# A change to a kernel

A Trainium2 kernel in Tile. Each change is traced through the code before it is run; then its result is given, and at the end why.

## The inputs

From the reference program:

~~~python
D_MODEL = 2048
BATCH = 1
SEQ = 256
DEPTH = 1
DEC_BATCH = 8
DEC_SEQ = 8
PAST_LEN = 2048
PAGE_SIZE = 128
D_MIX = D_MODEL
D_A = D_MIX // 2
A_HEADS = 8
A_EXPAND = 128
A_VDIM = D_A // A_HEADS
FORGET_DIM = A_HEADS * A_EXPAND
C_CONV = D_MIX - D_A
CONV_W = 31
CHUNK = 64
D_FF = 5632
MEM_LEN = 256
XA_HEADS = 4
XA_HDIM = 128
XA_DIM = XA_HEADS * XA_HDIM
D_IN = 2 * FORGET_DIM + 2 * D_A + 2 * C_CONV
EPS = 1e-6
FFN_RES = 0.5
kernel_name = 'hymba_hgrn2_conformer_macaron_step'
_drawn_inputs = setup_inputs
def setup_inputs(seed: int = 0) -> dict:
    key = jax.random.key(seed)
    ks = iter(jax.random.split(key, 48))
    def nrm(shape, scale):
        return scale * jax.random.normal(next(ks), shape, jnp.float32)
    def gain(shape):
        return 1.0 + nrm(shape, 0.05)
    return {
        'x_prompt': nrm((BATCH, SEQ, D_MODEL), 1.0),
        'x_sample': nrm((DEC_BATCH, DEC_SEQ, D_MODEL), 1.0),
        'mem_prompt': nrm((BATCH, MEM_LEN, D_MODEL), 1.0),
        'state_hgrn': nrm((DEPTH, DEC_BATCH, A_HEADS, A_EXPAND, A_VDIM), 0.1),
        'state_conv': nrm((DEPTH, DEC_BATCH, CONV_W - 1, C_CONV), 0.5),
        'cache_mem_k': nrm((DEPTH, DEC_BATCH, MEM_LEN, XA_HEADS, XA_HDIM), 1.0),
        'cache_mem_v': nrm((DEPTH, DEC_BATCH, MEM_LEN, XA_HEADS, XA_HDIM), 1.0),
        'norm_ffn1': gain((DEPTH, D_MODEL)),
        'ffn1_w_gate': nrm((DEPTH, D_MODEL, D_FF), D_MODEL ** -0.5),
        'ffn1_w_up': nrm((DEPTH, D_MODEL, D_FF), D_MODEL ** -0.5),
        'ffn1_w_down': nrm((DEPTH, D_FF, D_MODEL), D_FF ** -0.5),
        'norm_mix': gain((DEPTH, D_MODEL)),
        'w_in': nrm((DEPTH, D_MODEL, D_IN), D_MODEL ** -0.5),
        'hgrn_lb': nrm((DEPTH + 1, FORGET_DIM), 0.5),
        'hgrn_gnorm': gain((DEPTH, A_VDIM)),
        'conv_w': nrm((DEPTH, CONV_W, C_CONV), CONV_W ** -0.5),
        'conv_b': nrm((DEPTH, C_CONV), 0.02),
        'conv_ln_g': gain((DEPTH, C_CONV)),
        'conv_ln_b': nrm((DEPTH, C_CONV), 0.02),
        'w_out': nrm((DEPTH, D_MIX, D_MODEL), D_MIX ** -0.5),
        'norm_xattn': gain((DEPTH, D_MODEL)),
        'norm_mem': gain((DEPTH, D_MODEL)),
        'xattn_wq': nrm((DEPTH, D_MODEL, XA_DIM), D_MODEL ** -0.5),
        'xattn_wk': nrm((DEPTH, D_MODEL, XA_DIM), D_MODEL ** -0.5),
        'xattn_wv': nrm((DEPTH, D_MODEL, XA_DIM), D_MODEL ** -0.5),
        'xattn_wo': nrm((DEPTH, XA_DIM, D_MODEL), XA_DIM ** -0.5),
        'norm_ffn2': gain((DEPTH, D_MODEL)),
        'ffn2_w_gate': nrm((DEPTH, D_MODEL, D_FF), D_MODEL ** -0.5),
        'ffn2_w_up': nrm((DEPTH, D_MODEL, D_FF), D_MODEL ** -0.5),
        'ffn2_w_down': nrm((DEPTH, D_FF, D_MODEL), D_FF ** -0.5),
        'norm_final': gain((D_MODEL,)),
    }
def setup_inputs(seed=0):
    import zlib
    import numpy as np
    out = dict(_drawn_inputs(seed))
    spreads = {}
    factors = {'hgrn_gnorm': 3.158,
     'conv_b': 3.677,
     'conv_ln_b': 7.799,
     'norm_xattn': 8.0,
     'norm_ffn2': 3.359}
    for name, (base, spread) in spreads.items():
        noise = np.random.default_rng([zlib.crc32(name.encode()), seed]).standard_normal(out[name].shape)
        drawn = base * np.exp(spread * noise) if base else spread * noise
        out[name] = __import__('jax').numpy.asarray(drawn.astype(out[name].dtype))
    for name, factor in factors.items():
        out[name] = (out[name] * factor).astype(out[name].dtype)
    return out
~~~

## The kernel

This version passes the check below. Parts that the changes do not touch are left out, as marked.

~~~python
import dataclasses
import numpy as np
import concourse.bacc as bacc
import concourse.bass as bass
import concourse.tile as tile
from concourse import bass_utils, mybir
F32 = mybir.dt.float32
F32R = mybir.dt.float32r
U8 = mybir.dt.uint8
AF = mybir.ActivationFunctionType
ALU = mybir.AluOpType
AX = mybir.AxisListType
P = 128
DM = 2048
KT = DM // P
FF = 5632
FT = FF // P
NP = 256
NS = 64
T = NP + NS
NSEQ = 8
TS = 8
NH = 8
NC = 8
TAPS = 31
PAD = TAPS - 1
USEQ = PAD + TS
UW = PAD + NP + NSEQ * USEQ
XH = 4
MEM = 256
EPS = 1e-6
PARTS = [8, 8, 8, 8, 8, 4]
LEVELS = [(0, T), (1, T), (2, T), (4, T), (8, NP), (16, NP), (32, NP)]
V_NORM = {"ffn1": 0, "mix": 16, "xattn": 32, "mem": 48, "ffn2": 64, "final": 80}
V_LB = 96
V_GN = 112
V_CB = 113
V_LG = 121
V_LBIAS = 129
V_CW = 137
V_TOT = V_CW + TAPS * NC
G_TOT = 2 * 3 * FT + 8 + 48 + 16 + 4 + 4
def mixer_order():
    order = [("c", 0), ("c", 1)]
    for h in range(NH):
        order.append(("h", h))
        if h + 2 < NC:
            order.append(("c", h + 2))
    return order
def restride(ap, offset, dims):
    base = ap.ap
    return dataclasses.replace(ap, offset=ap.offset + offset, ap=[list(base[0])] + [list(d) for d in dims])
def hymba(tc, A, O):
    nc = tc.nc
    count = [0]
    def tl(pool, shape, dt, tag, bufs):
        count[0] += 1
        return pool.tile(shape, dt, tag=tag, name=f"{tag}_{count[0]}", bufs=bufs)
    def after(ins, first):
        tc.add_manual_dep(
            ins.ins,
            first.ins.name,
            mybir.DependencyInfo(mybir.DependencyClass.NoSync, mybir.DependencyReason.DATA),
            reason="accumulation",
        )
    with (
        tc.tile_pool(name="const", bufs=1) as cp,
        tc.tile_pool(name="main", bufs=1) as mp,
        tc.tile_pool(name="psum", bufs=1, space=bass.MemoryType.PSUM) as pp,
    ):
        def phase(name):
            return tc.tile_pool(name=name, bufs=1, reuse_waits="tile")
        def acc():
            return tl(pp, [P, 512], F32, "acc", 4)
        def sm():
            return tl(pp, [P, 512], F32, "sm", 4)
        vec = cp.tile([P, V_TOT], F32, name="vec")
        xs = [cp.tile([P, T], F32, name=f"x{k}") for k in range(KT)]
        ones = cp.tile([P, P], F32, name="ones")
        ident = cp.tile([P, P], F32, name="ident")
        eps = cp.tile([P, 1], F32, name="eps")
        msk = cp.tile([P, len(LEVELS), T], U8, name="msk")
        vmask = cp.tile([P, NSEQ], F32, name="vmask")
        at = [cp.tile([P, T], F32, name=f"at{i}") for i in range(2)]
        lb = cp.tile([P, NH], F32, name="lb")
        oml = cp.tile([P, NH], F32, name="oml")
        noml = cp.tile([P, NH], F32, name="noml")
        kT = cp.tile([P, XH, MEM], F32, name="kT")
        vM = cp.tile([P, 2, 512], F32, name="vM")
        def norm(name, k):
            c = V_NORM[name] + k
            return vec[:, c : c + 1]
        def split(hi, lo, src):
            nc.scalar.copy(hi, src)
            nc.vector.tensor_tensor(lo, src, hi.bitcast(F32), ALU.subtract)
        def pair(tag, w=T):
            return (tl(mp, [P, w], F32R, tag + "h", 16), tl(mp, [P, w], F32R, tag + "l", 16))
        fetched = [0]
        units = []
        upos = [0]
        def fetch():
            with tc.high_priority():
                raw = tl(mp, [P, 1024], F32, "raw", 3)
                g, u = divmod(fetched[0], 2)
                nc.sync.dma_start(raw, A["w"][g, :, u * 1024 : (u + 1) * 1024])
                hi = tl(mp, [P, 1024], F32R, "whi", 4)
                lo = tl(mp, [P, 1024], F32R, "wlo", 4)
                split(hi, lo, raw)
                units.append((hi, lo))
            fetched[0] += 1
        def unit():
            while fetched[0] < 2 * G_TOT and fetched[0] < upos[0] + 4:
                fetch()
            u = units[upos[0]]
            units[upos[0]] = None
            upos[0] += 1
            return u
        queues = []
        def pump():
            for q in queues:
                for _ in range(q["rate"]):
                    while q["jobs"]:
                        try:
                            next(q["jobs"][0])
                            break
                        except StopIteration:
                            q["jobs"].pop(0)
        def drain():
            while any(q["jobs"] for q in queues):
                pump()
            queues.clear()
        mms = [0]
        pace = [4]
        def tick(n):
            mms[0] += n
            if mms[0] >= pace[0]:
                mms[0] -= pace[0]
                pump()
        def mm3(out, w, kk, xh, xl, first, last):
            hi = w[0][:, kk * P : (kk + 1) * P]
            lo = w[1][:, kk * P : (kk + 1) * P]
            nc.tensor.matmul(out, hi, xh, start=first, stop=False)
            nc.tensor.matmul(out, hi, xl, start=False, stop=False)
            nc.tensor.matmul(out, lo, xh, start=False, stop=last)
            tick(1)
        def strip(xg, ps):
            for half in range(2):
                w = unit()
                for kk in range(8):
                    k = half * 8 + kk
                    mm3(ps, w, kk, *xg[k], k == 0, k == KT - 1)
        def root(r, ps, n):
            nc.scalar.activation(r, ps, AF.Ln, bias=eps, scale=1.0 / n)
            nc.scalar.activation(r, r, AF.Exp, scale=-0.5)
        class Stat:
            def __init__(self):
                self.total = tl(mp, [P, T], F32, "ssq", 1)
                self.n = 0
            def add(self, x):
                if self.n == 0:
                    nc.scalar.activation(self.total, x, AF.Square)
                else:
                    s = tl(mp, [P, T], F32, "sq", 2)
                    nc.scalar.activation(s, x, AF.Square)
                    if self.n < KT - 1:
                        nc.gpsimd.tensor_tensor(self.total, self.total, s, ALU.add)
                    else:
                        self.last = s
                self.n += 1
            def rstd(self):
                ps = sm()
                nc.tensor.matmul(ps[:, :T], ones, self.total, start=True, stop=False)
                nc.tensor.matmul(ps[:, :T], ones, self.last, start=False, stop=True)
                r = tl(mp, [P, T], F32, "r", 1)
                root(r, ps[:, :T], DM)
                return r
        def scaled_split(k, name):
            h, l = pair("xg")
            nc.scalar.activation(h, xs[k], AF.Copy, scale=norm(name, k))
            nc.vector.scalar_tensor_tensor(l, xs[k], norm(name, k), h.bitcast(F32), ALU.mult, ALU.subtract)
            return h, l
        def ffn(pool, xg, r, done):
            for pi, np_ in enumerate(PARTS):
                last_part = pi == len(PARTS) - 1
                hs = []
                for _ in range(np_):
                    pg = acc()
                    strip(xg, pg[:, :T])
                    t = tl(pool, [P, T], F32, "fa", 2)
                    nc.vector.tensor_tensor(t, pg[:, :T], r, ALU.mult)
                    nc.scalar.activation(t, t, AF.Silu)
                    nc.vector.tensor_tensor(t, t, r, ALU.mult)
                    pu = acc()
                    strip(xg, pu[:, :T])
                    hp = pair("h")
                    h = tl(pool, [P, T], F32, "fb", 2)
                    nc.vector.tensor_tensor(h, pu[:, :T], t, ALU.mult)
                    split(*hp, h)
                    hs.append(hp)
                w = None
                for n in range(KT):
                    if n * np_ % 8 == 0:
                        w = unit()
                    ps = acc()
                    for kk in range(np_):
                        mm3(ps[:, :T], w, n * np_ % 8 + kk, *hs[kk], kk == 0, kk == np_ - 1)
                    nc.vector.scalar_tensor_tensor(xs[n], ps[:, :T], 0.5, xs[n], ALU.mult, ALU.add)
                    if last_part:
                        done(n)
        nc.sync.dma_start(vec, A["vec"])
        for k in range(4):
            nc.sync.dma_start(xs[k], A["x"][k])
        fetch()
        for k in range(4, KT):
            nc.sync.dma_start(xs[k], A["x"][k])
        nc.gpsimd.memset(ones, 1.0)
        nc.gpsimd.memset(eps, EPS)
        with phase("ffn1") as fp:
            xg = [scaled_split(k, "ffn1") for k in range(KT)]
            stat = Stat()
            for k in range(KT):
                stat.add(xs[k])
            r = stat.rstd()
            nc.sync.dma_start(ident, A["ident"])
            nc.sync.dma_start(vmask, A["vmask"])
            for i0 in range(0, len(LEVELS), 3):
                i1 = min(i0 + 3, len(LEVELS))
                t = tl(fp, [P, 3, T], F32, "t4k", 2)
                nc.sync.dma_start(t[:, : i1 - i0], A["msk"][:, i0:i1, :])
                nc.vector.tensor_copy(msk[:, i0:i1, :], t[:, : i1 - i0])
            nc.gpsimd.memset(at[0], 0.0)
            nc.gpsimd.memset(at[1], 0.0)
            l0 = vec[:, V_LB : V_LB + NH]
            l1 = vec[:, V_LB + NH : V_LB + 2 * NH]
            lmax = cp.tile([P, NH], F32, name="lmax")
            le0 = cp.tile([P, NH], F32, name="le0")
            le1 = cp.tile([P, NH], F32, name="le1")
# ... lines 238 to 248 left out
            for g in range(4):
                m = tl(fp, [P, 1024], F32, "t4k", 2)
                nc.sync.dma_start(m, A["mem"][:, g, :])
                if g == 0:
                    nc.scalar.activation(mtot, m, AF.Square)
                else:
                    nc.scalar.activation(m, m, AF.Square)
                    nc.gpsimd.tensor_tensor(mtot, mtot, m, ALU.add)
            nc.gpsimd.tensor_tensor(mtot[:, :512], mtot[:, :512], mtot[:, 512:], ALU.add)
            nc.gpsimd.tensor_tensor(mtot[:, :MEM], mtot[:, :MEM], mtot[:, MEM:512], ALU.add)
            ps = sm()
            nc.tensor.matmul(ps[:, :MEM], ones, mtot[:, :MEM], start=True, stop=True)
            rmem = cp.tile([P, MEM], F32, name="rmem")
            root(rmem, ps[:, :MEM], DM)
            stat1 = Stat()
            ffn(fp, xg, r, lambda n: stat1.add(xs[n]))
        with phase("mixer") as wk:
            def tmp(tag, bufs=2, w=T):
                return tl(wk, [P, w], F32, tag, bufs)
            def mem_proj():
                pv = [acc() for _ in range(2)]
                for k in range(KT):
                    if k % 4 == 0:
                        m = tl(wk, [P, 4, MEM], F32, "t4", 4)
                        nc.sync.dma_start(m.rearrange("p a b -> p (a b)"), A["mem"][:, k // 4, :])
                    mx = m[:, k % 4, :]
                    nc.vector.scalar_tensor_tensor(mx, mx, norm("mem", k), rmem, ALU.mult, ALU.mult)
                    mh, ml = pair("h", MEM)
                    split(mh, ml, mx)
                    if k % 2 == 0:
                        w = unit()
                    b = slice(k % 2 * 512, k % 2 * 512 + 512)
                    for mt in range(2):
                        a = slice(mt * P, (mt + 1) * P)
                        nc.tensor.matmul(pv[mt], mh[:, a], w[0][:, b], start=k == 0, stop=False)
                        nc.tensor.matmul(pv[mt], mh[:, a], w[1][:, b], start=False, stop=False)
                        nc.tensor.matmul(pv[mt], ml[:, a], w[0][:, b], start=False, stop=k == KT - 1)
                        tick(2)
                return pv
            r = stat1.rstd()
            pv = mem_proj()
            for mt in range(2):
                nc.scalar.copy(vM[:, mt, :], pv[mt])
            nc.sync.dma_start(O["mv"], vM)
            xg = []
            for k in range(KT):
                t = tmp("gt")
                nc.vector.scalar_tensor_tensor(t, xs[k], norm("mix", k), r, ALU.mult, ALU.mult)
                hp = pair("xg")
                split(*hp, t)
                xg.append(hp)
            dws = [None] * NC
            csum = []
            oc = [None] * KT
# ... lines 303 to 321 left out
            def conv_taps(c, u, us):
# ... lines 323 to 325 left out
                for j in range(TAPS):
                    cw = vec[:, V_CW + j * NC + c : V_CW + j * NC + c + 1]
                    if j == 0:
                        nc.vector.tensor_scalar(dw[:, :NP], u[:, :NP], cw, cb, ALU.mult, ALU.add)
                        nc.vector.tensor_scalar(ds, us[:, :, :TS], cw, cb, ALU.mult, ALU.add)
                    else:
                        nc.vector.scalar_tensor_tensor(dw[:, :NP], u[:, j : j + NP], cw, dw[:, :NP], ALU.mult, ALU.add)
                        nc.vector.scalar_tensor_tensor(ds, us[:, :, j : j + TS], cw, ds, ALU.mult, ALU.add)
                    yield
                dws[c] = dw
                if c == 0:
                    csum.append(tmp("csum", 1))
                    nc.gpsimd.tensor_copy(csum[0], dw)
                else:
                    nc.gpsimd.tensor_tensor(csum[0], csum[0], dw, ALU.add)
            def conv_norm():
                ps = sm()
                nc.tensor.matmul(ps[:, :T], ones, csum[0], start=True, stop=True)
                mu = tmp("mu", 1)
                nc.scalar.mul(mu, ps[:, :T], 1.0 / (NC * P))
                vs = tmp("csum", 1)
                yield
                for c in range(NC):
                    nc.vector.tensor_tensor(dws[c], dws[c], mu, ALU.subtract)
                    if c == 0:
                        nc.scalar.activation(vs, dws[c], AF.Square)
                    else:
                        s = tl(mp, [P, T], F32, "sq", 2)
                        nc.scalar.activation(s, dws[c], AF.Square)
                        nc.gpsimd.tensor_tensor(vs, vs, s, ALU.add)
                    yield
                ps = sm()
                nc.tensor.matmul(ps[:, :T], ones, vs, start=True, stop=True)
                rs = tmp("mu", 1)
                root(rs, ps[:, :T], NC * P)
                yield
                for c in range(NC):
                    nc.vector.tensor_tensor(dws[c], dws[c], rs, ALU.mult)
                    nc.scalar.activation(
                        dws[c],
                        dws[c],
                        AF.Silu,
                        bias=vec[:, V_LBIAS + c : V_LBIAS + c + 1],
                        scale=vec[:, V_LG + c : V_LG + c + 1],
                    )
                    oc[NH + c] = pair("h")
                    split(*oc[NH + c], dws[c])
                    yield
            def head_in(h):
                s0 = tl(wk, [P, NSEQ, P], F32, "t4", 4)
                nc.sync.dma_start(s0, A["s0"][h])
                pf = acc()
                strip(xg, pf[:, :T])
                f = tmp("f")
                nc.scalar.activation(f, pf[:, :T], AF.Sigmoid)
                qk = tl(wk, [P, 2 * T], F32, "qk", 2)
                q, k = qk[:, :T], qk[:, T:]
                nc.gpsimd.tensor_scalar(k, f, noml[:, h : h + 1], oml[:, h : h + 1], ALU.mult, ALU.add)
                nc.gpsimd.tensor_scalar(f, f, oml[:, h : h + 1], lb[:, h : h + 1], ALU.mult, ALU.add)
                pq = acc()
                strip(xg, pq[:, :T])
                sg = tmp("sg", 2)
                nc.scalar.activation(sg, pq[:, :T], AF.Sigmoid)
                nc.vector.tensor_tensor(q, pq[:, :T], sg, ALU.mult)
                pi = acc()
                strip(xg, pi[:, :T])
                vT = tmp("vT")
                nc.scalar.copy(vT, pi[:, :T])
                pg = acc()
                strip(xg, pg[:, :T])
                gt = tmp("gt")
                nc.scalar.activation(gt, pg[:, :T], AF.Sigmoid)
                nc.vector.scalar_tensor_tensor(gt, pg[:, :T], vec[:, V_GN : V_GN + 1], gt, ALU.mult, ALU.mult)
                return s0, f, qk, vT, gt
            def to_tokens(src, tag, bufs):
                ps = sm()
                for b, t0 in enumerate((0, P, T - P)):
                    nc.tensor.transpose(ps[:, b * P : (b + 1) * P], src[:, t0 : t0 + P], ident)
                out = tl(wk, [P, 3, P], F32, tag, bufs)
                nc.scalar.copy(out.rearrange("p a b -> p (a b)"), ps[:, : 3 * P])
                return out
            def head(h, s0, f, qk, vT, gt):
                q, k = qk[:, :T], qk[:, T:]
                a = at[h % 2]
                fall = tmp("fall", 2)
                fp = f
                foff = 0
                vt = None
                for i, (H, w) in enumerate(LEVELS):
                    g = sm()
                    for b in range(2):
                        s = slice(b * P, (b + 1) * P)
                        nc.tensor.matmul(g[:, s], k[:, s], q[:, s], start=True, stop=True)
                    if w == T:
                        nc.tensor.matmul(g[:, NP:T], k[:, T - P :], q[:, NP:], start=True, stop=True)
                    if H == 0:
                        nc.vector.tensor_tensor(q, q, f, ALU.mult)
                    else:
                        nb = w // (2 * H)
                        dst = restride(qk, H, [[T - H, 2], [2 * H, nb], [1, H]])
                        mul = restride(fp, 0, [[1, 2], [2, nb], [0, H]])
                        nc.vector.tensor_tensor(dst, dst, mul, ALU.mult)
                        nf = fall[:, foff : foff + nb]
                        nc.vector.tensor_tensor(nf, restride(fp, 0, [[2, nb]]), restride(fp, 1, [[2, nb]]), ALU.mult)
                        if H == 4:
                            f8 = foff + NP // 8
                        fp = nf
                        foff += nb
                    nc.vector.copy_predicated(a[:, :w], msk[:, i, :w], g[:, :w])
                    if i == 1:
                        vt = to_tokens(vT, "vt", 2)
                    yield
                f64 = foff - NP // 64
                ket = to_tokens(k, "ket", 1)
                up = slice(64, P)
                vm = tl(wk, [P, NSEQ, P], F32, "t4", 4)
                nc.gpsimd.tensor_tensor(
                    vm[up],
                    vt[up, 2:3, :].to_broadcast([64, NSEQ, P]),
                    vmask[up].unsqueeze(2).to_broadcast([64, NSEQ, P]),
                    ALU.mult,
                )
                yield
                po = sm()
                first = nc.tensor.matmul(po[:, :P], vt[:, 0, :], a[:, :P], start=True, stop=False, skip_group_check=True)
                def more(*args):
                    after(nc.tensor.matmul(*args, start=False, stop=True, skip_group_check=True), first)
                more(po[:, P:NP], vt[:, 1, :], a[:, P:NP])
                more(po[:, NP:T], vt[:, 2, :], a[:, NP:])
                for i in range(NSEQ):
                    s = slice(NP + i * TS, NP + (i + 1) * TS)
                    more(po[:, s], s0[:, i, :], q[:, s])
                yield
                nc.gpsimd.tensor_tensor(
                    s0, s0, fall[:, f8 : f8 + NSEQ].unsqueeze(2).to_broadcast([P, NSEQ, P]), ALU.mult
                )
                pu = [sm(), sm()]
                st = tl(wk, [P, 4, P], F32, "st", 1)
                for c in range(4):
                    rows = slice((c % 2) * 64, (c % 2) * 64 + 64)
                    cs = slice(c // 2 * P, (c // 2 + 1) * P)
                    nc.tensor.matmul(pu[c % 2][:, cs], ket[rows, c // 2, :], vt[rows, c // 2, :], start=True, stop=True)
                yield
                for c in range(4):
                    cs = slice(c // 2 * P, (c // 2 + 1) * P)
# ... lines 471 to 485 left out
                for b in range(2):
# ... lines 487 to 493 left out
                    )
                    so = s0[:, 4 * b : 4 * b + 4, :].rearrange("p a b -> p (a b)")
                    nc.vector.tensor_tensor(so, so, ps, ALU.add)
                nc.sync.dma_start(O["ss"][h], s0)
                ps = sm()
                nc.tensor.matmul(ps[:, :T], ones, o2, start=True, stop=True)
                root(o2, ps[:, :T], P)
                yield
                nc.vector.tensor_tensor(o2, po[:, :T], o2, ALU.mult)
                nc.vector.tensor_tensor(o2, o2, gt, ALU.mult)
                oc[h] = pair("h")
                split(*oc[h], o2)
            hq = {"rate": 1, "jobs": []}
            cq = {"rate": 2, "jobs": []}
            queues.extend([hq, cq])
            for kind, i in mixer_order():
                if kind == "c":
                    cq["jobs"].append(conv_taps(i, *conv_in(i)))
                    if i == NC - 1:
                        cq["jobs"].append(conv_norm())
                else:
                    hq["jobs"].append(head(i, *head_in(i)))
            pv = mem_proj()
            drain()
            kM = tl(wk, [P, 2, 512], F32, "t4", 4)
            for mt in range(2):
                nc.scalar.copy(kM[:, mt, :], pv[mt])
            nc.sync.dma_start(O["mk"], kM)
            for h in range(XH):
                ps = sm()
                for mt in range(2):
                    s = slice(mt * P, (mt + 1) * P)
                    nc.tensor.transpose(ps[:, s], kM[:, mt, h * P : (h + 1) * P], ident)
                nc.scalar.copy(kT[:, h, :], ps[:, :MEM])
            stat = Stat()
            xn = []
            for n in range(KT):
                ps = acc()
                for half in range(2):
                    w = unit()
                    for kk in range(8):
                        src = oc[kk + (0 if half else NH)]
                        mm3(ps[:, :T], w, kk, *src, half == 0 and kk == 0, half == 1 and kk == 7)
                nc.vector.tensor_tensor(xs[n], ps[:, :T], xs[n], ALU.add)
                xn.append(scaled_split(n, "xattn"))
                stat.add(xs[n])
            xg = xn
        with phase("xattn") as ap:
            scale = float(128.0**-0.5)
            r = stat.rstd()
            qs = []
            qms = []
            os_ = []
            pm = ap.tile([P, 1024], F32, name="pm")
            nc.gpsimd.memset(pm, 0.0)
            for h in range(XH):
                qm = ap.tile([P, NSEQ, 32], F32, name=f"qm{h}")
                nc.gpsimd.memset(qm, 0.0)
                qms.append(qm)
            kv = {}
            def load_kv(name, j):
                for g in range(4):
                    t = tl(ap, [P, 1024], F32, "kv", 8)
                    nc.sync.dma_start(t, A[name][j, g])
                    kv[name, j, g] = t
            def exps(ps, out, n, sums):
                mx = tl(ap, [P, n], F32, f"mx{n}", 2)
                nc.vector.tensor_reduce(mx, ps, AX.X, ALU.max)
                nc.vector.tensor_scalar(mx, mx, -scale, None, ALU.mult)
                for j in range(n):
                    nc.scalar.activation(
                        out[:, j, :], ps[:, j, :], AF.Exp, bias=mx[:, j : j + 1], scale=scale, accum_out=sums[:, j : j + 1]
                    )
                nc.vector.reciprocal(sums, sums)
            def qstrip(h):
                ps = acc()
                strip(xg, ps[:, :T])
                q = tl(ap, [P, T], F32, "q", XH)
                nc.vector.tensor_tensor(q, ps[:, :T], r, ALU.mult)
                nc.gpsimd.tensor_copy(
                    restride(qms[h].rearrange("p a b -> p (a b)"), 0, [[128, 2], [40, 4], [1, TS]]),
                    restride(q, NP, [[32, 2], [TS, 4], [1, TS]]),
                )
                qs.append(q)
                os_.append(pair("h"))
            def attend(h):
                ps = sm()
# ... lines 581 to 670 left out
            stat = Stat()
            xg = []
            for n in range(KT):
                if n % 2 == 0:
                    w = unit()
                ps = acc()
                for kk in range(XH):
                    mm3(ps[:, :T], w, n % 2 * 4 + kk, *os_[kk], kk == 0, kk == XH - 1)
                nc.vector.tensor_tensor(xs[n], ps[:, :T], xs[n], ALU.add)
                xg.append(scaled_split(n, "ffn2"))
                stat.add(xs[n])
        with phase("ffn2") as fp:
            r = stat.rstd()
            stat1 = Stat()
            def last(n):
                stat1.add(xs[n])
                nc.scalar.activation(xs[n], xs[n], AF.Copy, scale=norm("final", n))
            ffn(fp, xg, r, last)
            r = stat1.rstd()
            for k in range(KT):
                eng = nc.gpsimd if k % 3 == 2 else nc.vector
                eng.tensor_tensor(xs[k], xs[k], r, ALU.mult)
                nc.sync.dma_start(O["y"][k], xs[k])
def strips(w):
    k, n = w.shape
    a = w.reshape(k // P, P, n // P, P).transpose(2, 1, 0, 3)
    return a.reshape(n // P, P, k)
def downs(w):
    out = []
    f0 = 0
    for np_ in PARTS:
        a = w[f0 * P : (f0 + np_) * P].reshape(np_, P, KT, P).transpose(2, 1, 0, 3)
        g = 16 // np_
        a = a.reshape(KT // g, g, P, np_ * P).transpose(0, 2, 1, 3)
        out.append(a.reshape(KT // g, P, 2048))
        f0 += np_
    return out
def ffn_groups(w_gate, w_up, w_down):
    g, u, d = strips(w_gate), strips(w_up), downs(w_down)
    out = []
    f0 = 0
    for pi, np_ in enumerate(PARTS):
        for j in range(f0, f0 + np_):
            out += [g[j : j + 1], u[j : j + 1]]
        out.append(d[pi])
        f0 += np_
    return out
def pack(i):
    f = {k: np.asarray(v) for k, v in i.items()}
    groups = ffn_groups(f["ffn1_w_gate"][0], f["ffn1_w_up"][0], f["ffn1_w_down"][0])
    def rows(w):
        return w.reshape(4, 4, P, 512).transpose(0, 2, 1, 3).reshape(4, P, 2048)
    groups.append(rows(f["xattn_wv"][0]))
    win = strips(f["w_in"][0])
    for kind, j in mixer_order():
        cols = (32 + j, 40 + j) if kind == "c" else (8 + j, j, 16 + j, 24 + j)
        groups += [win[c : c + 1] for c in cols]
    groups.append(rows(f["xattn_wk"][0]))
    wout = strips(f["w_out"][0])
    groups.append(np.concatenate([wout[:, :, 1024:], wout[:, :, :1024]], axis=2))
    groups.append(strips(f["xattn_wq"][0]))
    wo = strips(f["xattn_wo"][0])
    groups.append(wo.reshape(4, 4, P, 512).transpose(0, 2, 1, 3).reshape(4, P, 2048))
    groups += ffn_groups(f["ffn2_w_gate"][0], f["ffn2_w_up"][0], f["ffn2_w_down"][0])
    w = np.concatenate(groups, axis=0)
    x = np.concatenate([f["x_prompt"][0], f["x_sample"].reshape(NS, DM)], axis=0)
    x = np.ascontiguousarray(x.T).reshape(KT, P, T)
    mem = np.ascontiguousarray(f["mem_prompt"][0].T.reshape(KT, P, MEM).transpose(1, 0, 2)).reshape(P, 4, 1024)
    def cols(v):
        return v.reshape(-1, P).T
    vec = np.concatenate(
        [cols(f[n]) for n in ("norm_ffn1", "norm_mix", "norm_xattn", "norm_mem", "norm_ffn2", "norm_final")]
        + [cols(f[n]) for n in ("hgrn_lb", "hgrn_gnorm", "conv_b", "conv_ln_g", "conv_ln_b")]
        + [cols(f["conv_w"])],
        axis=1,
    )
    s0 = np.ascontiguousarray(f["state_hgrn"][0].transpose(1, 2, 0, 3))
    buf = np.zeros((NC, P, NSEQ, USEQ), np.float32)
    buf[:, :, :, :PAD] = f["state_conv"][0].reshape(NSEQ, PAD, NC, P).transpose(2, 3, 0, 1)
    ck = f["cache_mem_k"][0].reshape(4, 2, MEM, 2, 2, P).transpose(3, 0, 5, 1, 4, 2)
# ... lines 751 to 766 left out
    vmask = np.zeros((P, NSEQ), np.float32)
    for j in range(NSEQ):
        vmask[64 + j * TS : 64 + (j + 1) * TS, j] = 1.0
    return {
        "w": w,
        "x": x,
        "mem": mem,
        "vec": np.ascontiguousarray(vec),
        "s0": s0,
        "conv": buf.reshape(NC, P, NSEQ * USEQ),
        "ck": np.ascontiguousarray(ck).reshape(2, 4, P, 1024),
        "cv": np.ascontiguousarray(cv).reshape(2, 4, P, 1024),
        "ident": np.eye(P, dtype=np.float32),
        "msk": msk,
        "vmask": vmask,
    }
OUTS = {
    "y": (KT, P, T),
    "sp": (NH, P, P),
    "ss": (NH, P, NSEQ, P),
    "conv": (NC, P, PAD + NSEQ * USEQ),
    "mk": (P, 2, XH * P),
    "mv": (P, 2, XH * P),
}
def kernel(**inputs):
    arrays = {"in_" + k: v for k, v in pack(inputs).items()}
    nc = bacc.Bacc("TRN2", target_bir_lowering=False, num_devices=1, dynamic_dma_scratch_size=1024)
    A = {
        k[3:]: nc.dram_tensor(k, v.shape, mybir.dt.from_np(v.dtype), kind="ExternalInput").ap()
        for k, v in arrays.items()
    }
    O = {k: nc.dram_tensor("out_" + k, s, F32, kind="ExternalOutput").ap() for k, s in OUTS.items()}
    with tile.TileContext(nc) as tc:
        hymba(tc, A, O)
    res = bass_utils.run_bass_kernel_spmd(nc, [arrays], core_ids=[0]).results[0]
    got = {k: np.asarray(res["out_" + k]) for k in OUTS}
    y = got["y"].reshape(DM, T).T
    conv = got["conv"]
    cs = conv[:, :, PAD:].reshape(NC, P, NSEQ, USEQ)[:, :, :, TS:]
    return (
        np.ascontiguousarray(y[:NP]).reshape(1, NP, DM),
        np.ascontiguousarray(y[NP:]).reshape(NSEQ, TS, DM),
        got["sp"].reshape(1, 1, NH, P, P),
        np.ascontiguousarray(conv[:, :, :PAD].transpose(2, 0, 1)).reshape(1, 1, PAD, NC * P),
        np.ascontiguousarray(got["mk"].transpose(1, 0, 2)).reshape(1, 1, MEM, XH, P),
        np.ascontiguousarray(got["mv"].transpose(1, 0, 2)).reshape(1, 1, MEM, XH, P),
        np.ascontiguousarray(got["ss"].transpose(2, 0, 1, 3)).reshape(1, NSEQ, NH, P, P),
        np.ascontiguousarray(cs.transpose(2, 3, 0, 1)).reshape(1, NSEQ, PAD, NC * P),
    )
~~~

## The check

Each version is built for the chip and then run in the instruction-level simulator with its race detector on. The run must end, and the outputs must be finite and agree with the reference within bounds. A version can fail by a data race, a semaphore race, a deadlock, NaN or inf, wrong values, a read of memory that it has not written, or a refusal by the build. The simulator fills memory that was never written with NaN and refuses most reads of bytes that still belong to an earlier tile. Tile gives a tile its slot at its first write; tiles of one tag take their slots in the order in which the code first writes them, while other ready work may be reordered; a deadlock over slots is found when the kernel is built.

## Change 1, to the kernel above

~~~diff
--- before.py
+++ after.py
@@ -75,7 +75,8 @@
         def sm():
             return tl(pp, [P, 512], F32, "sm", 4)
         vec = cp.tile([P, V_TOT], F32, name="vec")
-        xs = [cp.tile([P, T], F32, name=f"x{k}") for k in range(KT)]
+        xgrp = [cp.tile([P, 4, T], F32, name=f"x{g}") for g in range(4)]
+        xs = [xgrp[k // 4][:, k % 4, :] for k in range(KT)]
         ones = cp.tile([P, P], F32, name="ones")
         ident = cp.tile([P, P], F32, name="ident")
         eps = cp.tile([P, 1], F32, name="eps")
@@ -87,6 +88,7 @@
         noml = cp.tile([P, NH], F32, name="noml")
         kT = cp.tile([P, XH, MEM], F32, name="kT")
         vM = cp.tile([P, 2, 512], F32, name="vM")
+        rmem = cp.tile([P, MEM], F32, name="rmem")
         def norm(name, k):
             c = V_NORM[name] + k
             return vec[:, c : c + 1]
@@ -154,10 +156,10 @@
             nc.scalar.activation(r, r, AF.Exp, scale=-0.5)
         class Stat:
             def __init__(self):
-                self.total = tl(mp, [P, T], F32, "ssq", 1)
                 self.n = 0
             def add(self, x):
                 if self.n == 0:
+                    self.total = tl(mp, [P, T], F32, "ssq", 1)
                     nc.scalar.activation(self.total, x, AF.Square)
                 else:
                     s = tl(mp, [P, T], F32, "sq", 2)
@@ -179,13 +181,15 @@
             nc.scalar.activation(h, xs[k], AF.Copy, scale=norm(name, k))
             nc.vector.scalar_tensor_tensor(l, xs[k], norm(name, k), h.bitcast(F32), ALU.mult, ALU.subtract)
             return h, l
-        def ffn(pool, xg, r, done):
+        def ffn(pool, xg, root_of, done, setup=None):
             for pi, np_ in enumerate(PARTS):
                 last_part = pi == len(PARTS) - 1
                 hs = []
                 for _ in range(np_):
                     pg = acc()
                     strip(xg, pg[:, :T])
+                    if pi == 0 and not hs:
+                        r = root_of()
                     t = tl(pool, [P, T], F32, "fa", 2)
                     nc.vector.tensor_tensor(t, pg[:, :T], r, ALU.mult)
                     nc.scalar.activation(t, t, AF.Silu)
@@ -207,20 +211,19 @@
                     nc.vector.scalar_tensor_tensor(xs[n], ps[:, :T], 0.5, xs[n], ALU.mult, ALU.add)
                     if last_part:
                         done(n)
-        nc.sync.dma_start(vec, A["vec"])
-        for k in range(4):
-            nc.sync.dma_start(xs[k], A["x"][k])
-        fetch()
-        for k in range(4, KT):
-            nc.sync.dma_start(xs[k], A["x"][k])
+                if pi == 0 and setup is not None:
+                    setup(pool)
+        nc.scalar.dma_start(vec, A["vec"])
+        for k0, k1 in ((0, 1), (1, 2), (2, 4), (4, 8), (8, 12), (12, 16)):
+            nc.scalar.dma_start(xgrp[k0 // 4][:, k0 % 4 : k0 % 4 + k1 - k0, :], A["x"][:, k0:k1, :])
         nc.gpsimd.memset(ones, 1.0)
         nc.gpsimd.memset(eps, EPS)
-        with phase("ffn1") as fp:
-            xg = [scaled_split(k, "ffn1") for k in range(KT)]
+        def first_root():
             stat = Stat()
             for k in range(KT):
                 stat.add(xs[k])
-            r = stat.rstd()
+            return stat.rstd()
+        def setup(fp):
             nc.sync.dma_start(ident, A["ident"])
             nc.sync.dma_start(vmask, A["vmask"])
             for i0 in range(0, len(LEVELS), 3):
@@ -258,14 +261,15 @@
             nc.gpsimd.tensor_tensor(mtot[:, :MEM], mtot[:, :MEM], mtot[:, MEM:512], ALU.add)
             ps = sm()
             nc.tensor.matmul(ps[:, :MEM], ones, mtot[:, :MEM], start=True, stop=True)
-            rmem = cp.tile([P, MEM], F32, name="rmem")
             root(rmem, ps[:, :MEM], DM)
+        with phase("ffn1") as fp:
+            xg = [scaled_split(k, "ffn1") for k in range(KT)]
             stat1 = Stat()
-            ffn(fp, xg, r, lambda n: stat1.add(xs[n]))
+            ffn(fp, xg, first_root, lambda n: stat1.add(xs[n]), setup)
         with phase("mixer") as wk:
             def tmp(tag, bufs=2, w=T):
                 return tl(wk, [P, w], F32, tag, bufs)
-            def mem_proj():
+            def mem_proj(tag, between=None):
                 pv = [acc() for _ in range(2)]
                 for k in range(KT):
                     if k % 4 == 0:
@@ -273,7 +277,7 @@
                         nc.sync.dma_start(m.rearrange("p a b -> p (a b)"), A["mem"][:, k // 4, :])
                     mx = m[:, k % 4, :]
                     nc.vector.scalar_tensor_tensor(mx, mx, norm("mem", k), rmem, ALU.mult, ALU.mult)
-                    mh, ml = pair("h", MEM)
+                    mh, ml = pair(tag, MEM)
                     split(mh, ml, mx)
                     if k % 2 == 0:
                         w = unit()
@@ -284,9 +288,12 @@
                         nc.tensor.matmul(pv[mt], mh[:, a], w[1][:, b], start=False, stop=False)
                         nc.tensor.matmul(pv[mt], ml[:, a], w[0][:, b], start=False, stop=k == KT - 1)
                         tick(2)
+                    if k == 3 and between is not None:
+                        between()
                 return pv
-            r = stat1.rstd()
-            pv = mem_proj()
+            roots = []
+            pv = mem_proj("h", lambda: roots.append(stat1.rstd()))
+            r = roots[0]
             for mt in range(2):
                 nc.scalar.copy(vM[:, mt, :], pv[mt])
             nc.sync.dma_start(O["mv"], vM)
@@ -335,9 +342,9 @@
                 dws[c] = dw
                 if c == 0:
                     csum.append(tmp("csum", 1))
-                    nc.gpsimd.tensor_copy(csum[0], dw)
+                    nc.scalar.copy(csum[0], dw)
                 else:
-                    nc.gpsimd.tensor_tensor(csum[0], csum[0], dw, ALU.add)
+                    nc.vector.tensor_tensor(csum[0], csum[0], dw, ALU.add)
             def conv_norm():
                 ps = sm()
                 nc.tensor.matmul(ps[:, :T], ones, csum[0], start=True, stop=True)
@@ -352,7 +359,7 @@
                     else:
                         s = tl(mp, [P, T], F32, "sq", 2)
                         nc.scalar.activation(s, dws[c], AF.Square)
-                        nc.gpsimd.tensor_tensor(vs, vs, s, ALU.add)
+                        nc.vector.tensor_tensor(vs, vs, s, ALU.add)
                     yield
                 ps = sm()
                 nc.tensor.matmul(ps[:, :T], ones, vs, start=True, stop=True)
@@ -380,23 +387,26 @@
                 nc.scalar.activation(f, pf[:, :T], AF.Sigmoid)
                 qk = tl(wk, [P, 2 * T], F32, "qk", 2)
                 q, k = qk[:, :T], qk[:, T:]
-                nc.gpsimd.tensor_scalar(k, f, noml[:, h : h + 1], oml[:, h : h + 1], ALU.mult, ALU.add)
-                nc.gpsimd.tensor_scalar(f, f, oml[:, h : h + 1], lb[:, h : h + 1], ALU.mult, ALU.add)
+                nc.scalar.activation(k, f, AF.Identity, bias=oml[:, h : h + 1], scale=noml[:, h : h + 1])
+                nc.scalar.activation(f, f, AF.Identity, bias=lb[:, h : h + 1], scale=oml[:, h : h + 1])
                 pq = acc()
                 strip(xg, pq[:, :T])
                 sg = tmp("sg", 2)
                 nc.scalar.activation(sg, pq[:, :T], AF.Sigmoid)
                 nc.vector.tensor_tensor(q, pq[:, :T], sg, ALU.mult)
+                late = {}
+                hq["jobs"].append(head(h, s0, f, qk, late))
                 pi = acc()
                 strip(xg, pi[:, :T])
                 vT = tmp("vT")
                 nc.scalar.copy(vT, pi[:, :T])
+                late["v"] = vT
                 pg = acc()
                 strip(xg, pg[:, :T])
                 gt = tmp("gt")
                 nc.scalar.activation(gt, pg[:, :T], AF.Sigmoid)
                 nc.vector.scalar_tensor_tensor(gt, pg[:, :T], vec[:, V_GN : V_GN + 1], gt, ALU.mult, ALU.mult)
-                return s0, f, qk, vT, gt
+                late["g"] = gt
             def to_tokens(src, tag, bufs):
                 ps = sm()
                 for b, t0 in enumerate((0, P, T - P)):
@@ -404,13 +414,12 @@
                 out = tl(wk, [P, 3, P], F32, tag, bufs)
                 nc.scalar.copy(out.rearrange("p a b -> p (a b)"), ps[:, : 3 * P])
                 return out
-            def head(h, s0, f, qk, vT, gt):
+            def head(h, s0, f, qk, late):
                 q, k = qk[:, :T], qk[:, T:]
                 a = at[h % 2]
                 fall = tmp("fall", 2)
                 fp = f
                 foff = 0
-                vt = None
                 for i, (H, w) in enumerate(LEVELS):
                     g = sm()
                     for b in range(2):
@@ -432,19 +441,15 @@
                         fp = nf
                         foff += nb
                     nc.vector.copy_predicated(a[:, :w], msk[:, i, :w], g[:, :w])
-                    if i == 1:
-                        vt = to_tokens(vT, "vt", 2)
                     yield
                 f64 = foff - NP // 64
                 ket = to_tokens(k, "ket", 1)
+                yield
+                vt = to_tokens(late["v"], "vt", 2)
                 up = slice(64, P)
                 vm = tl(wk, [P, NSEQ, P], F32, "t4", 4)
-                nc.gpsimd.tensor_tensor(
-                    vm[up],
-                    vt[up, 2:3, :].to_broadcast([64, NSEQ, P]),
-                    vmask[up].unsqueeze(2).to_broadcast([64, NSEQ, P]),
-                    ALU.mult,
-                )
+                for i in range(NSEQ):
+                    nc.scalar.activation(vm[up, i, :], vt[up, 2, :], AF.Copy, scale=vmask[up, i : i + 1])
                 yield
                 po = sm()
                 first = nc.tensor.matmul(po[:, :P], vt[:, 0, :], a[:, :P], start=True, stop=False, skip_group_check=True)
@@ -456,9 +461,8 @@
                     s = slice(NP + i * TS, NP + (i + 1) * TS)
                     more(po[:, s], s0[:, i, :], q[:, s])
                 yield
-                nc.gpsimd.tensor_tensor(
-                    s0, s0, fall[:, f8 : f8 + NSEQ].unsqueeze(2).to_broadcast([P, NSEQ, P]), ALU.mult
-                )
+                for i in range(NSEQ):
+                    nc.scalar.activation(s0[:, i, :], s0[:, i, :], AF.Copy, scale=fall[:, f8 + i : f8 + i + 1])
                 pu = [sm(), sm()]
                 st = tl(wk, [P, 4, P], F32, "st", 1)
                 for c in range(4):
@@ -500,7 +504,7 @@
                 root(o2, ps[:, :T], P)
                 yield
                 nc.vector.tensor_tensor(o2, po[:, :T], o2, ALU.mult)
-                nc.vector.tensor_tensor(o2, o2, gt, ALU.mult)
+                nc.vector.tensor_tensor(o2, o2, late["g"], ALU.mult)
                 oc[h] = pair("h")
                 split(*oc[h], o2)
             hq = {"rate": 1, "jobs": []}
@@ -512,8 +516,8 @@
                     if i == NC - 1:
                         cq["jobs"].append(conv_norm())
                 else:
-                    hq["jobs"].append(head(i, *head_in(i)))
-            pv = mem_proj()
+                    head_in(i)
+            pv = mem_proj("xg")
             drain()
             kM = tl(wk, [P, 2, 512], F32, "t4", 4)
             for mt in range(2):
@@ -540,7 +544,7 @@
             xg = xn
         with phase("xattn") as ap:
             scale = float(128.0**-0.5)
-            r = stat.rstd()
+            roots = []
             qs = []
             qms = []
             os_ = []
@@ -568,8 +572,10 @@
             def qstrip(h):
                 ps = acc()
                 strip(xg, ps[:, :T])
+                if h == 0:
+                    roots.append(stat.rstd())
                 q = tl(ap, [P, T], F32, "q", XH)
-                nc.vector.tensor_tensor(q, ps[:, :T], r, ALU.mult)
+                nc.vector.tensor_tensor(q, ps[:, :T], roots[0], ALU.mult)
                 nc.gpsimd.tensor_copy(
                     restride(qms[h].rearrange("p a b -> p (a b)"), 0, [[128, 2], [40, 4], [1, TS]]),
                     restride(q, NP, [[32, 2], [TS, 4], [1, TS]]),
@@ -680,17 +686,18 @@
                 xg.append(scaled_split(n, "ffn2"))
                 stat.add(xs[n])
         with phase("ffn2") as fp:
-            r = stat.rstd()
-            stat1 = Stat()
+            prev, stat1 = stat, Stat()
             def last(n):
                 stat1.add(xs[n])
                 nc.scalar.activation(xs[n], xs[n], AF.Copy, scale=norm("final", n))
-            ffn(fp, xg, r, last)
+                if n == 0:
+                    warm = cp.tile([P, 1], F32, name="warm")
+                    nc.scalar.activation(warm, eps, AF.Ln)
+            ffn(fp, xg, prev.rstd, last)
             r = stat1.rstd()
-            for k in range(KT):
-                eng = nc.gpsimd if k % 3 == 2 else nc.vector
-                eng.tensor_tensor(xs[k], xs[k], r, ALU.mult)
-                nc.sync.dma_start(O["y"][k], xs[k])
+            for g in range(4):
+                nc.vector.tensor_tensor(xgrp[g], xgrp[g], r.unsqueeze(1).to_broadcast([P, 4, T]), ALU.mult)
+                nc.sync.dma_start(O["y"][:, 4 * g : 4 * g + 4, :], xgrp[g])
 def strips(w):
     k, n = w.shape
     a = w.reshape(k // P, P, n // P, P).transpose(2, 1, 0, 3)
@@ -734,7 +741,7 @@
     groups += ffn_groups(f["ffn2_w_gate"][0], f["ffn2_w_up"][0], f["ffn2_w_down"][0])
     w = np.concatenate(groups, axis=0)
     x = np.concatenate([f["x_prompt"][0], f["x_sample"].reshape(NS, DM)], axis=0)
-    x = np.ascontiguousarray(x.T).reshape(KT, P, T)
+    x = np.ascontiguousarray(x.T.reshape(KT, P, T).transpose(1, 0, 2))
     mem = np.ascontiguousarray(f["mem_prompt"][0].T.reshape(KT, P, MEM).transpose(1, 0, 2)).reshape(P, 4, 1024)
     def cols(v):
         return v.reshape(-1, P).T
@@ -781,7 +788,7 @@
         "vmask": vmask,
     }
 OUTS = {
-    "y": (KT, P, T),
+    "y": (P, KT, T),
     "sp": (NH, P, P),
     "ss": (NH, P, NSEQ, P),
     "conv": (NC, P, PAD + NSEQ * USEQ),
@@ -800,7 +807,7 @@
         hymba(tc, A, O)
     res = bass_utils.run_bass_kernel_spmd(nc, [arrays], core_ids=[0]).results[0]
     got = {k: np.asarray(res["out_" + k]) for k in OUTS}
-    y = got["y"].reshape(DM, T).T
+    y = got["y"].transpose(2, 1, 0).reshape(T, DM)
     conv = got["conv"]
     cs = conv[:, :, PAD:].reshape(NC, P, NSEQ, USEQ)[:, :, :, TS:]
     return (
~~~

### Trace

1. The hunks in order.
 - `xs` becomes slices of four `xgrp` tiles [P,4,T].
 - `rmem` is declared earlier.
 - `Stat.total` ("ssq", 1 buf) is created in the first `add`.
 - `ffn` takes `root_of` and calls it after the first gate strip. `setup(pool)` runs after part 0.
 - `vec` and x load on the ACT queue. x becomes [P,KT,T].
 - The first mixer root moves into `mem_proj` after k=3. `mem_proj` takes a pair tag, "h" then "xg".
 - Conv sums move from GpSimd to DVE and ACT.
 - k, f, vm and the s0 scaling become ACT activations.
 - The head job is queued mid `head_in`, with `late` carrying vT and gt. `vt` is made after `ket`.
 - The xattn root moves into `qstrip(0)`, and the ffn2 root into `ffn`.
 - `warm` is added.
 - y is written per group as [P,KT,T], and host unpacking follows.

2. x layout. `x.T` is [2048,320]; `.reshape(KT,P,T).transpose(1,0,2)` gives [p,k,t]. The DMA ranges are (0,1), (1,2), (2,4) into group 0 offsets 0, 1, 2:4, then (4,8), (8,12), (12,16) into groups 1, 2, 3 offsets 0:4. All 16 columns are written once. xs[5] is `xgrp[1][:,1,:]`, which received x column 5. The output `transpose(2,1,0).reshape(T,DM)` puts feature k*128+p at the right place. Shapes agree on both sides of each DMA, and ACT may issue a plain DMA.

3. Can a read of xs[n] in a shared tile miss its writer? Every access still goes through a slice of the tracked tile, so the overlap of bytes is visible to Tile. The last update writes all of `xgrp[g]` after `last(n)` for its four n, and its DMA reads the same tile. In between, ACT scaling slice n and DVE adding slice n+1 touch disjoint bytes.

4. Roots and the single "ssq", "r" slots. In ffn1, `first_root` adds k=0..15, keeps the last square in "sq" and calls `rstd`; `r` is bound at `pi == 0 and not hs`, before its first use. `stat1` first writes "ssq" in the last part, n=0, after `rstd` read the old total. With the old eager `tl`, the slot would also have been given at first write, so moving the call changes nothing. After `stat1.add(15)` no "sq" allocation comes before `between()` at k=3. The mixer r then needs the ffn1 r, whose last read is in part 5: earlier in code. For xattn, the mixer `stat` holds "sq" until `qstrip(0)`, and `stat` is rebound only after the attention; for ffn2, `prev` keeps the old object and `stat1.add` starts in the last part, later than `prev.rstd`. No slot wait points backward.

5. Would the hidden attention lines still want `r`? The visible use was `qstrip`, now `roots[0]`; attend and attend_sample are partly left out, so nothing further is read from them.

6. `setup` after part 0. It writes ident, vmask, msk, at, lb, oml, noml, rmem (lines 238–248 are left out). see also `ones` and `eps`, needed by the first root, are memset before ffn1. `rmem` is the outer tile by closure, so the name reaches `mem_proj`.

7. Is `late["v"]` present when read? Ticks: each strip gives 16 `mm3`, hence 4 pumps at pace 4; all earlier counts (16 per strip, 8 or 4 per down column, 4 per k in `mem_proj`) are multiples of 4. The job is appended after strip two, so pi supplies pumps 1–4 and pg pumps 5–8. With rate 1, levels 0–6 take steps 1–7, `ket` takes step 8 and yields; `vt` is step 9, in the next `conv_in`, `head_in` or `mem_proj`. `late["v"]` is set after pump 4, `late["g"]` after pump 8, and its read is in the final step. If an older head still occupies the queue, the new one only starts later. Both keys exist in time.

8. Do earlier heads break two-slot tags? A middle head has 8 pumps in its own `head_in`, then 8 in a conv: step 16 is reached before `head_in(h+1)`. Printed yields number 12 (hidden lines could add some). For h=6, step 9 falls in `head_in(7)`; qk(7), f(7) use the second slot, while head 5 was finished. "t4" near the end: s0(6), s0(7), vm(6), m0, vm(7), m1. vm(7) needs a slot of head 6, whose accesses are in earlier code; m2 at k=8 can take m0's, last used at k=3. This does not close a cycle.

9. `mem_proj("xg")` needs 16 pairs from a tag whose 16 tiles are the mixer xg. Their last readers are the strips of `head_in(7)`, all emitted before; heads never read xg. The later `scaled_split(n,"xattn")` waits on matmuls of the `mem_proj` call, also earlier. [P,256] fits the [P,320] slot. The change even frees "h" for the 16 `oc` pairs.

10. PSUM "sm", 4 banks: po stays across yields, pu takes two, a temporary takes one. New `sm` calls in `rstd` occur with no head queued (first `mem_proj`, ffn, `qstrip(0)`) and are evacuated by `root`. `acc` holds pv or one strip (two in `conv_in`) alongside. The `more` matmuls still depend on `first`, and the bank-clearing rule in the Trainium skill's PSUM page is met as before because po's bank is its own.

11. New operands. `AF.Identity` with bias and scale [P,1]: the Trainium skill's ScalarE page computes func(scale*in+bias) with per-partition pointers, giving noml*f+oml into k before the second activation overwrites f. vm: partitions 64–127, scale `vmask[up,i:i+1]`, eight slices fill what the broadcast product filled. s0: scale column f8+i; f8=foff+32 at H=4, where nf has 40 columns, so 32..39 are the eight sequences. The po matmuls read s0 first in code, so the in-place scaling is ordered after them. `csum` copy and adds are whole [P,T] in SBUF; `vs` likewise. `r.unsqueeze(1).to_broadcast([P,4,T])` matches `xgrp[g]`, both starting at partition 0.

12. `warm` reads eps=1e-6 through Ln, finite and unused; its tile adds a few bytes. The rest of the SBUF footprint is unchanged; hidden tiles prevent a total.

13. Weighing: no fault is established. The riskiest new access is `late["v"]`, closed by the ninth step falling after pump 4; next is "xg" reuse, closed by all mixer strips preceding it. The residual risk is in unseen lines that may use moved names or space. The forecast is a pass.

Verdict before the run: it passes the check (chance of passing: 88 in 100).

### Result

The version passed the check.

## Why change 1 passed

A near version deadlocked:

~~~text
DeadlockException: Deadlock detected!
Tile hh_2003_14107 (needed by I-14109, InstTensorCopy from kernel.py::96) is waiting for a slot of tag 'hh' of pool 'main' (bufs=16); all of that tag's slots are held by hh_1454_10194, hh_1528_10769, hh_1602_11343, hh_1676_11917, hh_1750_12491, hh_1824_13065, hh_1905_13628, hh_1908_13648, hh_1910_13654, hh_1918_13689, hh_1920_13695, hh_1922_13713, hh_1924_13719, hh_1926_13725, hh_1935_13760, hh_2000_14100.
Tile whi_2013_14141 (needed by I-14143, InstTensorCopy from kernel.py::96) is waiting for a slot of tag 'whi' of pool 'main' (bufs=4); all of that tag's slots are held by whi_1974_13983, whi_1985_14033, whi_1993_14066, whi_2006_14113.
[cut]
~~~

From that version to this one:

~~~diff
--- before.py
+++ after.py
@@ -270,5 +270,5 @@
             def tmp(tag, bufs=2, w=T):
                 return tl(wk, [P, w], F32, tag, bufs)
-            def mem_proj(between=None):
+            def mem_proj(tag, between=None):
                 pv = [acc() for _ in range(2)]
                 for k in range(KT):
@@ -278,5 +278,5 @@
                     mx = m[:, k % 4, :]
                     nc.vector.scalar_tensor_tensor(mx, mx, norm("mem", k), rmem, ALU.mult, ALU.mult)
-                    mh, ml = pair("h", MEM)
+                    mh, ml = pair(tag, MEM)
                     split(mh, ml, mx)
                     if k % 2 == 0:
@@ -293,5 +293,5 @@
                 return pv
             roots = []
-            pv = mem_proj(lambda: roots.append(stat1.rstd()))
+            pv = mem_proj("h", lambda: roots.append(stat1.rstd()))
             r = roots[0]
             for mt in range(2):
@@ -518,5 +518,5 @@
                 else:
                     head_in(i)
-            pv = mem_proj()
+            pv = mem_proj("xg")
             drain()
             kM = tl(wk, [P, 2, 512], F32, "t4", 4)
~~~

The place nearest to breaking is tag "h": 16 slots, and `oc` keeps 8 head and 8 conv pairs live until the output projection. Once all 16 are written, another "h" pair cannot get a slot until that projection has read them, and the projection's weights must pass through the same four "whi" slots as the weights of `mem_proj`.

The near version used `pair("h", MEM)` in the second `mem_proj`. Its message shows all sixteen 'hh' slots held and hh_2003 waiting, with whi_2013 stuck too. Likely the 16 holders are the `oc` tiles, with hh_2000 from head 7 and hh_2003 a `mem_proj` tile, and the four whi holders are units that the rest of `mem_proj` still needs, so the projection cannot get its weights; the message gives line 96 for both waiting copies and no line for the holders.

Change 1 queues `head(h, s0, f, qk, late)` inside `head_in`, before two more strips, so head 7 gets 8 pumps earlier than in the passing kernel. There its `oc[h] = pair("h")` came seven pumps later in `mem_proj`, since change 1 also adds one yield, so fewer `mem_proj` pairs, if any, came after it; how many depends on the left-out part of `head`.

Here `mem_proj("xg")` asks for 16 pairs of a tag whose mixer tiles were last read by the strips of `head_in(7)`, already emitted. The later `scaled_split(n, "xattn")` waits only for earlier matmuls. The rule, slots given in first-write order and freed after the last access, is Tile's; the message shows only which slots are held and which tiles wait.

On a chip. No chip run of this version is shown, and a pass in the simulator leaves that open.

The trace in hindsight. Step 9 decided it: "xg" is free by then, and the move "frees "h" for the 16 `oc` pairs". It did not work out that the 8 pumps counted in step 7 bring head 7's `oc` pair ahead of more `mem_proj` pairs, which the old tag could not serve. Steps 5, 6, 8 and 12 touch left-out lines; step 8's "head 5 was finished" rests on the unseen yields of `head`. The pass settles the doubts over slot order, hidden uses of moved names and space for this build.

To carry over. When a change queues an interleaved job earlier, recount for each tag how many tiles stay live until a later reader, and check that code emitted before that reader does not ask the full tag for another slot while it holds all the slots of another tag that the reader needs.
